# A change to a kernel

A Trainium2 kernel in Tile for eight cores. Each change is traced through the code before it is run; then its result is given, and at the end why.

## The inputs

From the reference program:

~~~python
D_MODEL = 2048
BATCH = 1
SEQ = 256
DEPTH = 2
N_EVEN = (DEPTH + 1) // 2
N_ODD = DEPTH // 2
D_FF = 256 * ((8 * D_MODEL + 3 * 256 - 1) // (3 * 256))
A_WIDTH = D_MODEL
A_CHUNK = 128
A_GROUP = 128
A_HEADS = A_WIDTH // A_GROUP
B_HEAD_DIM = 64
B_WIDTH = D_MODEL
B_HEADS = B_WIDTH // B_HEAD_DIM
B_GROUPS = 4
B_HPG = B_HEADS // B_GROUPS
B_STATE = 128
B_CONV = 4
B_CHUNK = 128
B_CONV_CH = B_WIDTH + 2 * B_GROUPS * B_STATE
AB_IN = 2 * A_WIDTH + B_WIDTH + B_CONV_CH + B_HEADS
AB_MIX = A_WIDTH + B_WIDTH
ATT_HEAD_DIM = 128
N_ATT_HEADS = D_MODEL // ATT_HEAD_DIM
D_HEADS = N_ATT_HEADS // 4
C_HEADS = N_ATT_HEADS - D_HEADS
C_WIDTH = C_HEADS * ATT_HEAD_DIM
D_WIDTH = D_HEADS * ATT_HEAD_DIM
CD_IN = 3 * (C_WIDTH + D_WIDTH)
CD_MIX = C_WIDTH + D_WIDTH
C_QBLOCK = 128
MOBA_BLOCK = 256
MOBA_TOPK = 3
MOBA_QSUB = 32
kernel_name = "hybrid_gmlp_ssd_stickbreak_moba_block"
~~~

The reference program's inputs, by name, type and shape, before any split over the cores:

~~~text
x: bfloat16 [1, 256, 2048]
c: bfloat16 [1, 2048]
norm_mix_g: bfloat16 [2, 2048]
norm_ffn_g: bfloat16 [2, 2048]
ada_w: bfloat16 [2, 2048, 12288]
ada_b: bfloat16 [2, 12288]
ffn_w_gate: bfloat16 [2, 2048, 5632]
ffn_w_up: bfloat16 [2, 2048, 5632]
ffn_w_down: bfloat16 [2, 5632, 2048]
ab_w_in: bfloat16 [1, 2048, 9248]
ab_w_out: bfloat16 [1, 4096, 2048]
gm_ln_g: bfloat16 [1, 2048]
gm_ln_b: bfloat16 [1, 2048]
gm_w_s: bfloat16 [1, 16, 128, 128]
gm_b_s: bfloat16 [1, 16, 128]
ssd_conv_w: bfloat16 [1, 4, 3072]
ssd_conv_b: bfloat16 [1, 3072]
ssd_dt_bias: bfloat16 [1, 32]
ssd_a_log: bfloat16 [1, 32]
ssd_d: bfloat16 [1, 32]
ssd_norm_g: bfloat16 [1, 2048]
cd_w_in: bfloat16 [1, 2048, 6144]
cd_w_out: bfloat16 [1, 2048, 2048]
moba_q_norm_g: bfloat16 [1, 128]
moba_k_norm_g: bfloat16 [1, 128]
~~~

## The kernel

This version passes the check below. Parts that the changes do not touch are left out, as marked.

~~~python
import numpy as np
import concourse.bass as bass
from concourse import mybir
BF = mybir.dt.bfloat16
F32 = mybir.dt.float32
ALU = mybir.AluOpType
AF = mybir.ActivationFunctionType
AX = mybir.AxisListType
G8 = [list(range(8))]
AXES = ("core_a", "core_b", "hbm")
D = 2048
EPS = 1e-6
NEG_BIG = -1e30
NAD = 6
SCALE = 128 ** -0.5
def input_shard_spec():
    return {
        "ffn_w_gate": (None, None, AXES),
        "ffn_w_up": (None, None, AXES),
        "ffn_w_down": (None, AXES, None),
        "cd_w_out": (None, AXES, None),
        "gm_w_s": (None, AXES, None, None),
# ... lines 23 to 33 left out
def kernel(tc, ins, outs):
    nc = tc.nc
    sp, act, dve, pe, pool_e = nc.sync, nc.scalar, nc.vector, nc.tensor, nc.gpsimd
    from contextlib import ExitStack
    es = ExitStack()
    with es:
# ... lines 40 to 44 left out
        def C(name, shape, dt=F32):
            return cst.tile(shape, dt, name=name)
        ALIAS = {"nsq": "sq", "xb": "vn", "fin": "vn2", "negt": "dg", "w_t": "vT", "wtt": "vsq",
# ... lines 48 to 50 left out
        ONE = {"xc", "cvt", "vT", "vsq", "guT", "szT", "xtok", "cbm", "xdt", "xw", "Ssb", "yo", "ytok", "yT", "yz", "ysq", "yzg",
               "yb", "vtk", "vn2", "ya2", "zt", "vn"}
        def W(name, shape, dt=F32):
            tag = ALIAS.get(name, name)
            return wk.tile(shape, dt, name=name, tag=tag, bufs=1 if tag in ONE else 2)
        def MM(name):
            return pmm.tile([128, 512], F32, name=name, tag="mm")
        def SM(name, shape=(128, 512), dt=F32):
            return psm.tile(list(shape), dt, name=name, tag="sm")
        pid = sp.partition_id()
        sp256 = sp.snap(pid * 256)
        sp128g = sp.snap((pid // 2) * 128)
        isd = pid // 6
# ... lines 64 to 69 left out
        def wdma(out, in_, cost=0.8):
            i = sp.dma_start(out=out, in_=in_)
            tot = 0.0
            for j in range(len(last) - 1, -1, -1):
                tot += last[j][1]
                if tot >= 2.9:
                    tc.add_manual_dep(i.ins, last[j][0].ins.name,
                                      mybir.DependencyInfo(mybir.DependencyClass.Sync, mybir.DependencyReason.DATA),
                                      reason="pace")
                    break
            last.append((i, cost))
            for _ in range(1):
                if small:
                    small.pop(0)()
            return i
        def wa(name):
            return wp.tile([128, 2048], BF, name=name, tag="wa", bufs=14)
        def wd(name):
            return wp.tile([128, 2048], BF, name=name, tag="wd", bufs=NAD)
        def kview(w2d):
            return w2d.rearrange("(k p) n -> p k n", p=128)
# ... lines 91 to 96 left out
        act.dma_start(out=V1[14:16, :], in_=ins["norm_ffn_g"][:, :])
        sp.dma_start(out=V1[0:12, :], in_=ins["ada_b"].rearrange("l (c d) -> (l c) d", c=6)[:, bass.ds(sp256, 256)])
        def later(out, in_):
            small.append(lambda: sp.dma_start(out=out, in_=in_))
        V2 = W("V2", [12, 256], BF)
        dve.memset(V2[:], 0.0)
        later(V2[0:1, :], ins["ssd_norm_g"][:, :])
        later(V2[1:5, :], ins["ssd_conv_w"][0][:, bass.ds(sp256, 256)])
        later(V2[11:12, 0:128], ins["moba_q_norm_g"][:, :])
        cbr = C("cbr", [1, 512], BF)
        later(cbr[:, 0:256], ins["ssd_conv_b"][:, bass.ds(sp256, 256)])
        for j in range(2):
            cs = slice(128 * j, 128 * j + 128)
# ... lines 110 to 124 left out
        for r in range(8):
            s_ = 1.0 if r >= 6 else 0.0
            tab[r] = [s_, 1 - s_, -(1 - s_) / 2, (1 - s_) / 2 + s_, s_ / 128, s_ * EPS + 1 - s_, 0, 0]
        seltab = nc.inline_tensor(tab, name="seltab")
        SEL = C("SEL", [128, 8])
        later(SEL[:], seltab[bass.ds(pid, 1), :].broadcast_to([128, 8]))
        ones_f = C("ones_f", [128, 128])
        dve.memset(ones_f[:], 1.0)
        id_f = C("id_f", [128, 128])
        pool_e.affine_select(out=id_f[:], in_=ones_f[:], pattern=[[-1, 128]], compare_op=ALU.is_equal,
                             fill=0.0, base=0, channel_multiplier=1)
        tri_f = C("tri_f", [128, 128])
        pool_e.affine_select(out=tri_f[:], in_=ones_f[:], pattern=[[1, 128]], compare_op=ALU.is_ge,
                             fill=0.0, base=0, channel_multiplier=-1)
        tri2 = C("tri2", [128, 128])
        pool_e.affine_select(out=tri2[:], in_=ones_f[:], pattern=[[-1, 128]], compare_op=ALU.is_ge,
                             fill=0.0, base=0, channel_multiplier=1)
        id_b = C("id_b", [128, 128], BF)
        tri_b = C("tri_b", [128, 128], BF)
        dve.tensor_copy(out=tri_b[:], in_=tri_f[:])
        dve.tensor_copy(out=id_b[:], in_=id_f[:])
        onec = C("onec", [128, 2], BF)
        dve.memset(onec[:], 1.0)
        one_row = C("one_row", [1, 128], BF)
        dve.memset(one_row[:], 1.0)
        mhalf = C("mhalf", [128, 4])
        dve.memset(mhalf[:], -0.5)
        L = {}
        def kview(w2d):
            return w2d.rearrange("(k p) n -> p k n", p=128)
        def load256(src, off, name, alloc):
            t = []
            for q in range(2):
                w = alloc(name)
                v = w[:].rearrange("p (k n) -> p k n", k=8)
                for e in range(2):
                    wdma(v[:, 4 * e:4 * e + 4, :], src[:, 8 * q + 4 * e:8 * q + 4 * e + 4, bass.ds(off, 256)])
                t.append(w)
            return t
        def ada_load(l, c):
            L["ada", l, c] = load256(kview(ins["ada_w"][l]), sp256 + c * 2048, "ada", wd)
        def gu_load(l):
            t = []
            gv = kview(ins["ffn_w_gate"][l])
            uv = kview(ins["ffn_w_up"][l])
            for q in range(8):
                w = wp.tile([128, 2, 1408], BF, name="wg", tag="wg", bufs=8)
                wdma(w[:, :, 0:704], gv[:, 2 * q:2 * q + 2, :], 1.1)
                wdma(w[:, :, 704:1408], uv[:, 2 * q:2 * q + 2, :], 1.1)
                t.append(w)
            L["gu", l] = t
        def down_load(l):
            t = []
            for i in range(6):
                w = wa("wdn")
                if i == 0:
                    wdma(w[64:128, :], ins["ffn_w_down"][l][0:64, :])
                else:
                    wdma(w[:], ins["ffn_w_down"][l][128 * i - 64:128 * i + 64, :], 1.6)
                t.append(w)
            L["down", l] = t
        ada_load(0, 1)
        ada_load(0, 0)
        abw = kview(ins["ab_w_in"][0])
        L["xs"] = load256(abw, sp256 + 6144, "abw", wa)
        t = []
        for q in range(2):
            w = wa("abw")
            v = w[:].rearrange("p (k s n) -> p k s n", k=8, s=2)
            for s_ in range(2):
                wdma(v[:, :, s_, :], abw[:, 8 * q:8 * q + 8, bass.ds(sp128g + 8192 + 512 * s_, 128)], 1.5)
            t.append(w)
        L["bc"] = t
        wdt = C("wdt", [128, 16, 4], BF)
        wdma(wdt[:], abw[:, :, bass.ds(sp4 + 9216, 4)])
        L["v"] = load256(abw, sp256 + 2048, "abw", wa)
        L["u"] = load256(abw, sp256, "abw", wa)
        L["z"] = load256(abw, sp256 + 4096, "abw", wa)
        L["about"] = []
        for kt in range(4):
            w = wa("abo")
            off = (2048 if kt >= 2 else 0) + 128 * (kt % 2)
            wdma(w[:], ins["ab_w_out"][0][bass.ds(sp256 + off, 128), :], 1.6)
            L["about"].append(w)
        while small:
            small.pop(0)()
        for c in (2, 4, 3):
            ada_load(0, c)
        gu_load(0)
        down_load(0)
        ada_load(0, 5)
        for c in (1, 0):
            ada_load(1, c)
        cdw = kview(ins["cd_w_in"][0])
        L["k"] = load256(cdw, cdk + 1536, "cdw", wa)
        L["q"] = load256(cdw, cdq, "cdw", wa)
        L["vv"] = load256(cdw, cdv + 3072, "cdw", wa)
        L["cdout"] = []
        for i in range(2):
            w = wa("cdo")
            wdma(w[:], ins["cd_w_out"][0][128 * i:128 * i + 128, :], 1.6)
            L["cdout"].append(w)
        for c in (2, 4, 3):
            ada_load(1, c)
        gu_load(1)
        down_load(1)
        ada_load(1, 5)
        ugf, ug, rd, lnx, ybx = [], [], [], [], []
        for h in range(2):
            ugf.append(C(f"ug{h}", [128, 8, 130]))
            ug.append(ugf[h][:].bitcast(BF))
            rd.append(C(f"rd{h}", [128, 8, 256], BF))
        lnx = [C("lnx", [128, 8, 4])]
        ybx = [C("ybx", [128, 8, 2])]
        cc = es.enter_context(tc.collective(replica_groups=G8, sems=22,
                                            shared_outs=[t_[:] for t_ in ugf + rd + lnx + ybx]))
        es.enter_context(tc.manual_schedule(engines={mybir.EngineType.PE, mybir.EngineType.Pool, mybir.EngineType.DVE,
                                                   mybir.EngineType.Activation}))
        sem_i = [0]
        def send(dst, src, **kw):
            s_ = cc.sems[sem_i[0]]
            sem_i[0] += 1
            inc = cc.remote_dma_broadcast_einops(dst, src, remote_sem=s_, **kw)
            cc.wait_inc(s_, inc, acquire=[dst])
        def take(gen, n):
            for _ in range(n):
                if next(gen, "end") == "end":
                    return
                yield
        def weave(dense, *sides):
            sides = list(sides)
            for _ in dense:
                for g in list(sides):
                    if next(g, "end") == "end":
                        sides.remove(g)
        def drain(*gens):
            gens = list(gens)
            while gens:
                for g in list(gens):
                    if next(g, "end") == "end":
                        gens.remove(g)
        def seq(*gens):
            for g in gens:
                yield from g
        pc = SM("pc", [128, 512], BF)
        pe.transpose(pc[:, 0:16], cT[:], id_b[0:16, 0:16])
        cact = C("cact", [128, 16], BF)
        cth = C("cth", [128, 16])
        chf = C("chf", [128, 16])
        act.preload_act_table_set("gelu_apprx_tanh_and_others")
        act.activation(out=cth[:], in_=pc[:, 0:16], func=AF.Tanh, scale=0.5)
        dve.tensor_scalar(out=chf[:], in0=pc[:, 0:16], scalar1=0.5, scalar2=None, op0=ALU.mult)
        dve.scalar_tensor_tensor(out=cact[:], in0=cth[:], scalar=1.0, in1=chf[:], op0=ALU.add, op1=ALU.mult)
        vec1 = C("vec1", [128, 2, 16])
        pv = SM("pv", [128, 512], BF)
        for j in range(2):
            pe.transpose(pv[:, 16 * j:16 * j + 16], V1[:, 128 * j:128 * j + 128], id_b[0:16, 0:16])
        dve.tensor_copy(out=vec1[:], in_=pv[:, 0:32].rearrange("p (j n) -> p j n", j=2))
        xo = C("xo", [128, 2, 256])
        for h in range(2):
            px = SM("px", [128, 512], BF)
            for j in range(2):
                pe.transpose(px[:, 128 * j:128 * j + 128], xt[:, h, 128 * j:128 * j + 128], id_b[:])
            dve.tensor_copy(out=xo[:, :, 128 * h:128 * h + 128],
                            in_=px[:, 0:256].rearrange("p (j t) -> p j t", j=2))
        mods = C("mods", [128, 2, 6, 2])
        gsc = C("gsc", [128, 2, 2, 2])
        gate1 = C("gate1", [128, 2, 2, 2])
        def ada_mm(l, c):
            t = L["ada", l, c]
            ps = SM("pada")
            for j in range(2):
                for k in range(16):
                    pe.matmul(ps[:, j:j + 1], t[k // 8][:, (k % 8) * 256 + 128 * j:(k % 8) * 256 + 128 * j + 128],
                              cact[:, k:k + 1], start=(k == 0), stop=(k == 15))
                yield
            dve.tensor_tensor(out=mods[:, l, c, :].unsqueeze(2), in0=ps[:, 0:2].unsqueeze(2),
                              in1=vec1[:, :, 6 * l + c:6 * l + c + 1], op=ALU.add)
            w = 1 if c >= 3 else 0
            if c % 3 == 1:
                row = 12 + 2 * w + l
                dve.scalar_tensor_tensor(out=gsc[:, l, w, :].unsqueeze(2), in0=mods[:, l, c, :].unsqueeze(2), scalar=1.0,
                                         in1=vec1[:, :, row:row + 1], op0=ALU.add, op1=ALU.mult)
            elif c % 3 == 2:
                dve.tensor_scalar(out=gate1[:, l, w, :], in0=mods[:, l, c, :], scalar1=1.0, scalar2=None, op0=ALU.add)
        def norm_send(l, w, h):
            ts = slice(128 * h, 128 * h + 128)
            payf = W("pay", [128, 130])
            pay = payf[:].bitcast(BF)
            sq = W("nsq", [128, 2, 128], BF)
            dve.tensor_scalar(out=pay[:, 0:128], in0=xo[:, 0, ts], scalar1=gsc[:, l, w, 0:1], scalar2=None, op0=ALU.mult)
            act.activation(out=sq[:], in_=xo[:, :, ts], func=AF.Square)
            act.mul(out=pay[:, 129:257], in_=xo[:, 1, ts], mul=gsc[:, l, w, 1:2])
            for j in range(2):
                dve.tensor_copy(out=pay[:, 129 * j + 128:129 * j + 129], in_=mods[:, l, 3 * w, j:j + 1])
            yield
            ps = SM("pns")
            for j in range(2):
                pe.matmul(ps[:, 0:1], sq[:, j, :], onec[:, 0:1], start=(j == 0), stop=(j == 1))
            dve.tensor_copy(out=payf[:, 129:130], in_=ps[:, 0:1])
            send(ugf[h][:], payf[:], repeat="R p f -> S p R f")
        drain(ada_mm(0, 1))
        drain(ada_mm(0, 0))
        for h in range(2):
            drain(norm_send(0, 0, h))
        vec2 = C("vec2", [128, 2, 12])
        cdiag = C("cdiag", [128, 4, 4, 128], BF)
        h4f = C("h4f", [128, 12])
        an = C("an", [128, 4])
        dskip = C("dskip", [128, 4, 128], BF)
        wT = C("wT", [128, 2, 128], BF)
        half_row = C("half_row", [1, 256], BF)
        dve.memset(half_row[:], 0.5)
        def mixer_consts():
            pv2 = SM("pv2", [128, 512], BF)
            for j in range(2):
                pe.transpose(pv2[:, 16 * j:16 * j + 12], V2[:, 128 * j:128 * j + 128], id_b[0:12, 0:12])
            dve.tensor_copy(out=vec2[:], in_=pv2[:, 0:32].rearrange("p (j n) -> p j n", j=2)[:, :, 0:12])
            for t in range(4):
                for k in range(4):
                    col = vec2[:, t, 1 + k:2 + k] if t < 2 else vec2[:, t - 2, 6 + k:7 + k]
                    dve.tensor_scalar(out=cdiag[:, t, k, :], in0=id_b[:], scalar1=col, scalar2=0.5, op0=ALU.mult,
                                      op1=ALU.mult)
        def mixer_consts2():
            for hd in range(4):
                dve.tensor_scalar(out=dskip[:, hd, :], in0=id_b[:], scalar1=h4f[:, 8 + hd:9 + hd], scalar2=None,
                                  op0=ALU.mult)
            pw = SM("pw", [128, 512], BF)
            for j in range(2):
                pe.transpose(pw[:, 128 * j:128 * j + 128], gws[:, j, :], id_b[:])
            for j in range(2):
                dve.tensor_tensor(out=wT[:, j, :], in0=pw[:, 128 * j:128 * j + 128], in1=tri_f[:], op=ALU.mult)
            yield
        NEGB = C("NEGB", [128, 128], BF)
        gqk = C("gqk", [128, 1])
        zcol = C("zcol", [128, 1])
        def attn_consts():
            t = W("negt", [128, 128])
            dve.scalar_tensor_tensor(out=t[:], in0=id_f[:], scalar=SEL[:, 1:2], in1=tri2[:],
                                     op0=ALU.mult, op1=ALU.subtract)
            dve.tensor_scalar(out=NEGB[:], in0=t[:], scalar1=1.0, scalar2=NEG_BIG, op0=ALU.add, op1=ALU.mult)
            dve.tensor_tensor(out=gqk[:], in0=vec2[:, 0, 11:12], in1=vec2[:, 1, 11:12], op=ALU.mult)
            dve.tensor_scalar(out=gqk[:], in0=gqk[:], scalar1=SEL[:, 0:1], scalar2=SEL[:, 1:2], op0=ALU.mult, op1=ALU.add)
            dve.memset(zcol[:], 0.0)
        def rsq_col(src_ap, n, scale, eps, name):
            t = W(name + "t", [128, n])
            dve.tensor_scalar(out=t[:], in0=src_ap, scalar1=scale, scalar2=eps, op0=ALU.mult, op1=ALU.add)
            r = W(name + "r", [128, n])
            pool_e.tensor_tensor(out=r[:], in0=t[:], in1=mhalf[:, 0:n], op=ALU.pow)
            return r
        def bc_diag(col):
            dg = W("dg", [128, 128])
            dve.tensor_scalar(out=dg[:], in0=id_f[:], scalar1=col, scalar2=None, op0=ALU.mult)
            return dg
        def bc_mm(dg):
            ps = SM("pbc")
            pe.matmul(ps[:, 0:128], ones_f[:], dg[:], start=True, stop=True)
            return ps
        def rs_begin(h):
            ss = W("nss", [128, 1])
            dve.tensor_reduce(out=ss[:], in_=ugf[h][:, :, 129:130].rearrange("p r o -> p (r o)"), axis=AX.X, op=ALU.add)
            r = rsq_col(ss[:], 1, 1.0 / D, EPS, "nr")
            return r, bc_diag(r[:])
        def rs_end(dg):
            ps = bc_mm(dg)
            bc = W("nbc", [128, 128])
            act.copy(out=bc[:], in_=ps[:, 0:128])
            return bc
        def mv(h, k, n=129):
            return ug[h][:, k // 2, 129 * (k % 2):129 * (k % 2) + n]
        def scaled(ps, n, bc):
            pv_ = ps[:, 0:129 * n].rearrange("p (n f) -> p n f", n=n)
            t = W("ev", [128, 3, 128])
            dve.tensor_tensor(out=t[:, 0:n, :], in0=pv_[:, :, 0:128], in1=bc[:].unsqueeze(1).broadcast_to([128, n, 128]),
                              op=ALU.mult)
            sh = W("evs", [128, 3])
            act.copy(out=sh[:, 0:n].unsqueeze(2), in_=pv_[:, :, 128:129])
            return t, sh
        def fin2(ps, bc, out, func=AF.Identity):
            t, sh = scaled(ps, 2, bc)
            for j in range(2):
                act.activation(out=out[:, j, :], in_=t[:, j, :], func=func, bias=sh[:, j:j + 1])
        def proj2(h, wt, name, out):
            ps = MM(name)
            for j in range(2):
                for k in range(16):
                    c0 = (k % 8) * 256 + 128 * j
                    pe.matmul(ps[:, 129 * j:129 * j + 129], wt[k // 8][:, c0:c0 + 128], mv(h, k),
                              start=(k == 0), stop=(k == 15))
                yield
            out.append(ps)
        def out_proj(h, kts, split):
            src = W("a2as", [128, 16, 128], BF)
            banks = [MM("po") for _ in range(4)]
            def mm(g, m, i):
                wt, mvv = kts[i]
                p0 = 64 if mvv.shape[0] == 64 else 0
                c0 = (4 * g + m) * 128
                pe.matmul(banks[g][:, 128 * m:128 * m + 128], wt[p0:128, c0:c0 + 128], mvv,
                          start=(i == 0 and (m == 0 or split == 0)), stop=(i == len(kts) - 1 and (m == 3 or split == 0)))
            for g in range(4):
                for m in range(4):
                    for i in range(split):
                        mm(g, m, i)
                if split:
                    yield
            for g in range(4):
                for m in range(4):
                    for i in range(split, len(kts)):
                        mm(g, m, i)
                o = src[:, 4 * g:4 * g + 4, :].rearrange("p a t -> p (a t)")
                if g % 2 == 0:
                    act.copy(out=o, in_=banks[g][:])
                else:
                    dve.tensor_copy(out=o, in_=banks[g][:])
                yield
            send(rd[h][:].rearrange("p r (j t) -> p r j t", j=2), src[:].rearrange("p (s j) t -> p s j t", j=2),
                 rearrange="R p S j t -> S p R j t")
        def resid(l, w, h):
            ps = SM("pred")
            for r in range(8):
                pe.matmul(ps[:, 0:256], id_b[:], rd[h][:, r, :], start=(r == 0), stop=(r == 7))
            ts = slice(128 * h, 128 * h + 128)
            for j in range(2):
                dve.scalar_tensor_tensor(out=xo[:, j, ts], in0=ps[:, 128 * j:128 * j + 128],
                                         scalar=gate1[:, l, w, j:j + 1], in1=xo[:, j, ts], op0=ALU.mult, op1=ALU.add)
            yield
        def chain(l, w, h, delay):
            for _ in range(delay):
                yield
            yield from resid(l, w, h)
            yield from norm_send(l + w, 1 - w, h)
        S = dict(r=[None] * 2, bc=[None] * 2)
        xraw = C("xraw", [128, 4, 259], BF)
        dve.memset(xraw[:, :, 0:3], 0.0)
        def need(d, *keys):
            while not all(k in d for k in keys):
                yield
        def ab_xs(h):
            S["r"][h], dg = rs_begin(h)
            o = []
            yield from proj2(h, L["xs"], "pxs", o)
            S["bc"][h] = rs_end(dg)
            fin2(o[0], S["bc"][h], xraw[:, 0:2, 3 + 128 * h:131 + 128 * h])
        def ab_bc(h):
            o = []
            yield from proj2(h, L["bc"], "pbc", o)
            fin2(o[0], S["bc"][h], xraw[:, 2:4, 3 + 128 * h:131 + 128 * h])
        def ab_dt():
            dve.tensor_copy(out=h4f[:], in_=h4[:])
            pd = SM("pdt")
            for k in range(16):
                pe.matmul(pd[:, 8:12], mv(0, k)[:, 128:129].broadcast_to([128, 128]), wdt[:, k, :],
                          start=(k == 0), stop=(k == 15))
            dtb2 = W("dtb2", [128, 4])
            dve.tensor_tensor(out=dtb2[:], in0=pd[:, 8:12], in1=h4f[:, 0:4], op=ALU.add)
            for h in range(2):
                for k in range(16):
                    pe.matmul(pd[:, 4 * h:4 * h + 4], mv(h, k, 128), wdt[:, k, :], start=(k == 0), stop=(k == 15))
            dtr = W("dtr", [128, 2, 4])
            for h in range(2):
                dve.scalar_tensor_tensor(out=dtr[:, h, :], in0=pd[:, 4 * h:4 * h + 4], scalar=S["r"][h][:], in1=dtb2[:],
                                         op0=ALU.mult, op1=ALU.add)
            S["dtr"] = dtr
            yield
        def hold(key, name):
            def f(h):
                S[key, h] = []
                yield from proj2(h, L[key], name, S[key, h])
            return f
        ab_v, ab_u = hold("v", "pv1"), hold("u", "pu")
        vT = W("vT", [128, 2, 2, 128], BF)
        vsq = W("vsq", [128, 2, 2, 128], BF)
        gu = W("guT", [128, 2, 2, 128], BF)
        sz = W("szT", [128, 2, 2, 128], BF)
        def ab_v_act():
            for h in range(2):
                fin2(S["v", h][0], S["bc"][h], vT[:, h], AF.Gelu_apprx_tanh)
            act.activation(out=vsq[:], in_=vT[:], func=AF.Square)
            S["vsq"] = True
            return
            yield
        def ab_u_act():
            for h in range(2):
                fin2(S["u", h][0], S["bc"][h], gu[:, h], AF.Gelu_apprx_tanh)
            S["gu"] = True
            return
            yield
        def ab_z(h):
            o = []
            yield from proj2(h, L["z"], "pz", o)
            zt = W("zt", [128, 2, 128])
            t, sh = scaled(o[0], 2, S["bc"][h])
            dve.tensor_tensor(out=t[:, 0:2, :], in0=t[:, 0:2, :], in1=sh[:, 0:2].unsqueeze(2).broadcast_to([128, 2, 128]),
                              op=ALU.add)
            act.activation(out=zt[:], in_=t[:, 0:2, :], func=AF.Tanh, scale=0.5)
            dve.scalar_tensor_tensor(out=sz[:, h], in0=zt[:], scalar=1.0, in1=t[:, 0:2, :], op0=ALU.add, op1=ALU.mult)
            S["sz", h] = True
        def ssd():
            yield from need(S, "dtr")
            xc = W("xc", [128, 4, 256], BF)
            cvt = W("cvt", [128, 4, 256], BF)
            for b in range(2):
                pcv = SM("pcv")
                for t in (2 * b, 2 * b + 1):
                    o = pcv[:, 256 * (t % 2):256 * (t % 2) + 256]
                    for k in range(4):
                        pe.matmul(o, cdiag[:, t, k, :], xraw[:, t, k:k + 256], start=(k == 0), stop=False)
                    pe.matmul(o, cbr[:, 128 * t:128 * t + 128], half_row[:], start=False, stop=True)
                o = cvt[:, 2 * b:2 * b + 2, :].rearrange("p t n -> p (t n)")
                act.activation(out=o, in_=pcv[:], func=AF.Tanh)
# ... lines 536 to 563 left out
            for h in range(2):
                ts = slice(128 * h, 128 * h + 128)
                pe.matmul(pcb[:, ts], xc[:, 2, ts], xc[:, 3, ts], start=True, stop=True)
            cbm = W("cbm", [128, 2, 128], BF)
            dve.tensor_tensor(out=cbm[:], in0=pcb[:, 0:256].rearrange("p (h t) -> p h t", h=2),
# ... lines 569 to 577 left out
            M = [None, None]
# ... lines 579 to 618 left out
            for h in range(2):
                for hd in range(4):
                    cs = slice(256 * h + 64 * hd, 256 * h + 64 * hd + 64)
                    pe.matmul(py[:, cs], M[h][:, hd, :], xdt[:, h, hd, :], start=True, stop=False)
                    pe.matmul(py[:, cs], dskip[:, hd, :], xtok[:, cs], start=False, stop=True)
            ytok = W("ytok", [128, 512], BF)
            dve.tensor_copy(out=ytok[:, 0:256], in_=py[:, 0:256])
# ... lines 626 to 641 left out
            for h in range(2):
                yield from need(S, ("sz", h))
                dve.scalar_tensor_tensor(out=yz[:, h], in0=yT[:, h], scalar=0.5, in1=sz[:, h], op0=ALU.mult, op1=ALU.mult)
                act.activation(out=ysq[:, h], in_=yz[:, h], func=AF.Square)
# ... lines 646 to 668 left out
        def gmlp():
            yield from need(S, "vsq")
            yield
            ps = SM("plns")
# ... lines 673 to 706 left out
            yield
            yield from need(S, "gu")
            pm = SM("pmix")
            for h in range(2):
                for j in range(2):
                    cs = slice(128 * j, 128 * j + 128)
                    o = pm[:, 256 * h + 128 * j:256 * h + 128 * j + 128]
                    pe.matmul(o, vn[:, h, cs], wT[:, j, :], start=True, stop=False)
                    pe.matmul(o, one_row[:], bs[:, cs], start=False, stop=True)
            ya = W("ya2", [128, 2, 2, 128], BF)
            dve.tensor_tensor(out=ya[:].rearrange("p h j t -> p (h j t)"), in0=pm[:],
                              in1=gu[:].rearrange("p h j t -> p (h j t)"), op=ALU.mult)
            S["ya"] = ya
        def ab_out(h):
            kts = [(L["about"][j], S["ya"][:, h, j, :]) for j in range(2)]
            kts += [(L["about"][2 + j], S["yb"][:, h, j, :]) for j in range(2)]
            yield from out_proj(h, kts, 2)
        acts = [None, None]
        GROUPS = ((0, 1, 2), (5, 6, 7), (3, 4), (8, 9, 10))
        def up_evac(h, tiles, ps, bc, sg, a):
            n = len(tiles)
            t, sh = scaled(ps, n, bc)
            for i, c in enumerate(tiles):
                if c <= 5:
                    act.activation(out=sg[64:128, c, :], in_=t[0:64, i, :], func=AF.Silu, bias=sh[0:64, i:i + 1])
                if c <= 4:
                    act.activation(out=sg[0:64, c + 1, :], in_=t[64:128, i, :], func=AF.Silu, bias=sh[64:128, i:i + 1])
                if c >= 5:
                    p0 = 64 if c == 5 else 0
                    dve.scalar_tensor_tensor(out=a[p0:128, c - 5, :], in0=t[p0:128, i, :], scalar=sh[p0:128, i:i + 1],
                                             in1=sg[p0:128, c - 5, :], op0=ALU.add, op1=ALU.mult)
        def ffn_up(l, h, kouter):
            r, dg = rs_begin(h)
            bc = None
            sg = W("sgt", [128, 6, 128], BF)
            a = W("act", [128, 6, 128], BF)
            acts[h] = a
            def mm(ps, i, c, k, start, stop):
                pe.matmul(ps[:, 129 * i:129 * i + 129], L["gu", l][k // 2][:, k % 2, 128 * c:128 * c + 128], mv(h, k),
                          start=start, stop=stop)
            if kouter:
                banks = [MM("pgu") for _ in range(4)]
                for k in range(16):
                    for ps, tiles in zip(banks, GROUPS):
                        for i, c in enumerate(tiles):
                            mm(ps, i, c, k, k == 0 and i == 0, k == 15 and i == len(tiles) - 1)
                    if k == 3:
                        bc = rs_end(dg)
                    if k % 2 == 1:
                        yield
                for ps, tiles in zip(banks, GROUPS):
                    up_evac(h, tiles, ps, bc, sg, a)
            else:
                for tiles in GROUPS:
                    ps = MM("pgu")
                    for i, c in enumerate(tiles):
                        for k in range(16):
                            mm(ps, i, c, k, k == 0, k == 15)
                        if i < len(tiles) - 1:
                            yield
                    if bc is None:
                        bc = rs_end(dg)
                    up_evac(h, tiles, ps, bc, sg, a)
                    yield
        def ffn_down(l, h):
            kts = [(L["down", l][i], acts[h][64 if i == 0 else 0:128, i, :]) for i in range(6)]
            yield from out_proj(h, kts, 3)
        kall = C("kall", [128, 2, 256], BF)
        vtok = [C(f"vtok{h}", [128, 2, 128], BF) for h in range(2)]
        A = [dict(), dict()]
        def cd_proj(h):
            s = A[h]
            ts = slice(128 * h, 128 * h + 128)
            r, dg = rs_begin(h)
            o = []
            yield from proj2(h, L["k"], "pk", o)
            bc = rs_end(dg)
            qk = W("qk", [128, 4, 128], BF)
            fin2(o[0], bc, qk[:, 2:4, :])
            yield from proj2(h, L["q"], "pq", o)
            fin2(o[1], bc, qk[:, 0:2, :])
            sq = W("qksq", [128, 4, 128], BF)
            act.activation(out=sq[:], in_=qk[:], func=AF.Square)
            s["sq"], s["qk"] = sq, qk
            yield from proj2(h, L["vv"], "pvv", o)
            vr = W("vraw", [128, 2, 128], BF)
            fin2(o[2], bc, vr)
            s["vr"] = vr
        def attn(h):
            s = A[h]
            ts = slice(128 * h, 128 * h + 128)
            yield from need(s, "sq")
            yield
            ps = SM("pqs")
# ... lines 801 to 803 left out
            qsc, qsh, qsn = W("qsc", [128, 2]), W("qsh", [128, 2]), W("qsn", [128, 2])
            dve.tensor_scalar(out=qsn[:], in0=r4[:, 0:2], scalar1=-SCALE, scalar2=None, op0=ALU.mult)
            dve.tensor_scalar(out=qsc[:], in0=r4[:, 0:2], scalar1=SCALE, scalar2=None, op0=ALU.mult)
            dve.tensor_scalar(out=qsh[:], in0=r4[:, 0:2], scalar1=0.5 * SCALE, scalar2=None, op0=ALU.mult)
            dgs = [bc_diag(r4[:, 2 + i:3 + i]) for i in range(2)]
            yield
            for i in range(2):
                pb = bc_mm(dgs[i])
                dve.scalar_tensor_tensor(out=kall[:, i, ts], in0=s["qk"][:, 2 + i, :], scalar=gqk[:], in1=pb[:, 0:128],
                                         op0=ALU.mult, op1=ALU.mult)
            yield from need(s, "vr")
            pt = SM("pvt2", [128, 512], BF)
            for i in range(2):
                pe.transpose(pt[:, 128 * i:128 * i + 128], s["vr"][:, i, :], id_b[:])
            act.copy(out=vtok[h][:].rearrange("p i t -> p (i t)"), in_=pt[:, 0:256])
            K = 128 * (h + 1)
            pls = []
            for i in range(2):
                pl = SM("plog")
                pls.append(pl)
                pe.matmul(pl[:, 0:K], s["qk"][:, i, :], kall[:, i, 0:K], start=True, stop=False)
                pe.matmul(pl[:, K - 128:K], id_b[:], NEGB[:], start=False, stop=True)
            th = W("keep", [128, 2, 256])
            mx = W("mx", [128, 2])
            e_t = W("e_t", [128, 2, 256])
            sm = W("smx", [128, 2])
            for i in range(2):
                act.activation(out=th[:, i, 0:K], in_=pls[i][:, 0:K], func=AF.Tanh, scale=qsh[:, i:i + 1])
                dve.tensor_reduce(out=mx[:, 1 - i:2 - i], in_=pls[1 - i][:, 0:K], axis=AX.X, op=ALU.max)
            nmx = W("nmx", [128, 2])
            dve.scalar_tensor_tensor(out=nmx[:], in0=mx[:], scalar=-1e20, in1=qsn[:], op0=ALU.max, op1=ALU.mult)
            for i in range(2):
                act.activation(out=e_t[:, i, 0:K], in_=pls[i][:, 0:K], func=AF.Exp, scale=qsc[:, i:i + 1],
                               bias=nmx[:, i:i + 1], accum_out=sm[:, i:i + 1])
            R = W("R", [128, 2, 260])
            dve.memset(R[:, :, K:K + 1], 1.0)
            dve.tensor_scalar(out=th[:, :, 0:K], in0=th[:, :, 0:K], scalar1=SEL[:, 2:3], scalar2=SEL[:, 3:4],
                              op0=ALU.mult, op1=ALU.add)
            zb = zcol[:].broadcast_to([128, K])
            for i in range(2):
                dve.tensor_tensor_scan(out=R[:, i, 0:K][:, ::-1], data0=th[:, i, 0:K][:, ::-1], data1=zb, initial=1.0,
                                       op0=ALU.mult, op1=ALU.add)
            dve.tensor_scalar(out=sm[:], in0=sm[:], scalar1=SEL[:, 1:2], scalar2=None, op0=ALU.add)
            dve.reciprocal(out=sm[:], in_=sm[:])
            dve.tensor_scalar(out=sm[:], in0=sm[:], scalar1=SEL[:, 0:1], scalar2=None, op0=ALU.mult)
            dve.tensor_tensor(out=th[:, :, 0:K], in0=R[:, :, 1:K + 1], in1=R[:, :, 0:K], op=ALU.subtract)
            w_t = W("w_t", [128, 2, 256], BF)
            wv = w_t[:, :, 0:K]
            for i in range(2):
                dve.scalar_tensor_tensor(out=wv[:, i, :], in0=e_t[:, i, 0:K], scalar=sm[:, i:i + 1], in1=th[:, i, 0:K],
                                         op0=ALU.mult, op1=ALU.add)
            for _ in range(5):
                yield
            pt = SM("pwt", [128, 512], BF)
            nb = h + 1
            for i in range(2):
                for b in range(nb):
                    o = (i * nb + b) * 128
                    pe.transpose(pt[:, o:o + 128], wv[:, i, 128 * b:128 * b + 128], id_b[:])
            wtt = W("wtt", [128, 512], BF)
            dve.tensor_copy(out=wtt[:, 0:256 * nb], in_=pt[:, 0:256 * nb])
            yield
            po = SM("pyo2")
            for i in range(2):
                for b in range(nb):
                    o = (i * nb + b) * 128
                    pe.matmul(po[:, 128 * i:128 * i + 128], vtok[b][:, i, :], wtt[:, o:o + 128],
                              start=(b == 0), stop=(b == nb - 1))
            y = W("yat", [128, 2, 128], BF)
            act.copy(out=y[:].rearrange("p i t -> p (i t)"), in_=po[:, 0:256])
            s["y"] = y
        def cd_out(h):
            yield from out_proj(h, [(L["cdout"][i], A[h]["y"][:, i, :]) for i in range(2)], 0)
        def final(h, delay):
            for _ in range(delay):
                yield
            yield from resid(1, 1, h)
            xb = W("xb", [128, 2, 128], BF)
            dve.tensor_copy(out=xb[:], in_=xo[:, :, 128 * h:128 * h + 128])
            yield
            pf = SM("pfin", [128, 512], BF)
            for j in range(2):
                pe.transpose(pf[:, 128 * j:128 * j + 128], xb[:, j, :], id_b[:])
            fin = W("fin", [128, 128])
            act.copy(out=fin[:].bitcast(BF), in_=pf[:, 0:256])
            send(ugf[h][:, :, 0:128], fin[:], repeat="R p f -> S p R f")
            sp.dma_start(out=outs[0][0][128 * h:128 * h + 128, :].rearrange("p (r f) -> p r f", r=8),
                         in_=ug[h][:, :, 0:256])
        def take(gen, n):
            for _ in range(n):
                if next(gen, "end") == "end":
                    return
                yield
        mixer_consts()
        sd, gm = ssd(), gmlp()
        weave(seq(ab_xs(0), ab_xs(1), ab_bc(0), ab_bc(1), ab_dt(), mixer_consts2()))
        weave(seq(ab_v(0), ab_v(1)), sd)
        while "exp" not in S:
            next(sd)
        act.preload_act_table_set("gelu_apprx_tanh_and_others")
        weave(seq(ab_v_act(), ab_u(0), ab_u(1), ab_u_act()), sd)
        weave(seq(ab_z(0), ab_z(1), ada_mm(0, 2), ada_mm(0, 4), ada_mm(0, 3)), sd, gm)
        drain(gm)
        o0 = ab_out(0)
        weave(take(o0, 4), sd)
        while "yb" not in S:
            next(sd, None)
        drain(o0)
        c0, c1 = chain(0, 0, 0, 3), chain(0, 0, 1, 1)
        weave(ab_out(1), c0)
        drain(c0)
        def ffn_stage(l, n1, n0, f):
            act.preload_act_table_set("silu_and_others")
            weave(ffn_up(l, 0, False), n1)
            drain(n1)
            weave(ffn_down(l, 0))
            weave(ffn_up(l, 1, False), f, n0)
            weave(ffn_down(l, 1), f, n0)
        f = seq(ada_mm(0, 5), ada_mm(1, 1), ada_mm(1, 0))
        c0 = chain(0, 1, 0, 5)
        ffn_stage(0, c1, c0, f)
        drain(f, c0)
        attn_consts()
        act.preload_act_table_set("exp_and_others")
        a0, a1 = attn(0), attn(1)
        c1 = chain(0, 1, 1, 1)
        weave(cd_proj(0), c1)
        drain(c1)
        f = seq(ada_mm(1, 2), ada_mm(1, 4), ada_mm(1, 3))
        weave(take(a0, 4))
        weave(cd_proj(1), a0)
        drain(a0)
        weave(cd_out(0), a1)
        c0 = chain(1, 0, 0, 6)
        weave(f, a1, c0)
        drain(a1)
        c1 = chain(1, 0, 1, 1)
        weave(cd_out(1), c0)
        drain(c0)
        f0 = final(0, 5)
        ffn_stage(1, c1, f0, ada_mm(1, 5))
        drain(f0)
        drain(final(1, 0))
~~~

## The check

Each version is built for the chip and then run in the instruction-level simulator with its race detector on. The run must end, and the outputs must be finite and agree with the reference within bounds. A version can fail by a data race, a semaphore race, a deadlock, NaN or inf, wrong values, a read of memory that it has not written, or a refusal by the build. The simulator fills memory that was never written with NaN and refuses most reads of bytes that still belong to an earlier tile. Tile gives a tile its slot at its first write; tiles of one tag take their slots in the order in which the code first writes them, while other ready work may be reordered; a deadlock over slots is found when the kernel is built. The race detector takes semaphore waits and drains, with what follows from them, as order. Queue order serves between TensorE's matmuls and transposes, except in the row-tile case below; on another engine it does not order a compute instruction's write after an earlier compute instruction's read, whatever the distance. It also counts as data races, when nothing orders them, two engines on one PSUM bank and 32-partition quadrant, reads included; two matmuls from different row tiles of one tiling mode into one bank and quadrant; and two Pool instructions in which different Q7 cores both read or both write the same 16 partitions, the cores being counted from each operand's start partition. A wait on an engine's compute instruction covers its earlier compute instructions. Most reads of SBUF or PSUM bytes last written under another tensor's name are refused, padding included.

## Change 1, to the kernel above

~~~diff
--- before.py
+++ after.py
@@ -198,8 +198,8 @@
         wdt = C("wdt", [128, 16, 4], BF)
         wdma(wdt[:], abw[:, :, bass.ds(sp4 + 9216, 4)])
         L["v"] = load256(abw, sp256 + 2048, "abw", wa)
+        L["z"] = load256(abw, sp256 + 4096, "abw", wa)
         L["u"] = load256(abw, sp256, "abw", wa)
-        L["z"] = load256(abw, sp256 + 4096, "abw", wa)
         L["about"] = []
         for kt in range(4):
             w = wa("abo")
@@ -314,9 +314,10 @@
             sq = W("nsq", [128, 2, 128], BF)
             dve.tensor_scalar(out=pay[:, 0:128], in0=xo[:, 0, ts], scalar1=gsc[:, l, w, 0:1], scalar2=None, op0=ALU.mult)
             act.activation(out=sq[:], in_=xo[:, :, ts], func=AF.Square)
-            act.mul(out=pay[:, 129:257], in_=xo[:, 1, ts], mul=gsc[:, l, w, 1:2])
+            dve.tensor_scalar(out=pay[:, 129:257], in0=xo[:, 1, ts], scalar1=gsc[:, l, w, 1:2], scalar2=None, op0=ALU.mult)
             for j in range(2):
                 dve.tensor_copy(out=pay[:, 129 * j + 128:129 * j + 129], in_=mods[:, l, 3 * w, j:j + 1])
+            yield
             yield
             ps = SM("pns")
             for j in range(2):
@@ -422,9 +423,17 @@
                 c0 = (4 * g + m) * 128
                 pe.matmul(banks[g][:, 128 * m:128 * m + 128], wt[p0:128, c0:c0 + 128], mvv,
                           start=(i == 0 and (m == 0 or split == 0)), stop=(i == len(kts) - 1 and (m == 3 or split == 0)))
+            if split and kts[0][1].shape[0] == 64:
+                for g in range(4):
+                    for m in range(4):
+                        mm(g, m, 0)
+                yield
+                lo = 1
+            else:
+                lo = 0
             for g in range(4):
                 for m in range(4):
-                    for i in range(split):
+                    for i in range(lo, split):
                         mm(g, m, i)
                 if split:
                     yield
@@ -448,11 +457,10 @@
             for j in range(2):
                 dve.scalar_tensor_tensor(out=xo[:, j, ts], in0=ps[:, 128 * j:128 * j + 128],
                                          scalar=gate1[:, l, w, j:j + 1], in1=xo[:, j, ts], op0=ALU.mult, op1=ALU.add)
-            yield
         def chain(l, w, h, delay):
             for _ in range(delay):
                 yield
-            yield from resid(l, w, h)
+            resid(l, w, h)
             yield from norm_send(l + w, 1 - w, h)
         S = dict(r=[None] * 2, bc=[None] * 2)
         xraw = C("xraw", [128, 4, 259], BF)
@@ -877,7 +885,7 @@
         def final(h, delay):
             for _ in range(delay):
                 yield
-            yield from resid(1, 1, h)
+            resid(1, 1, h)
             xb = W("xb", [128, 2, 128], BF)
             dve.tensor_copy(out=xb[:], in_=xo[:, :, 128 * h:128 * h + 128])
             yield
@@ -901,8 +909,9 @@
         while "exp" not in S:
             next(sd)
         act.preload_act_table_set("gelu_apprx_tanh_and_others")
-        weave(seq(ab_v_act(), ab_u(0), ab_u(1), ab_u_act()), sd)
-        weave(seq(ab_z(0), ab_z(1), ada_mm(0, 2), ada_mm(0, 4), ada_mm(0, 3)), sd, gm)
+        weave(seq(ab_v_act(), ab_z(0)), sd)
+        weave(seq(ab_z(1), ab_u(0), ab_u(1), ab_u_act()), sd, gm)
+        weave(seq(ada_mm(0, 2), ada_mm(0, 4), ada_mm(0, 3)), sd, gm)
         drain(gm)
         o0 = ab_out(0)
         weave(take(o0, 4), sd)
@@ -916,13 +925,14 @@
             act.preload_act_table_set("silu_and_others")
             weave(ffn_up(l, 0, False), n1)
             drain(n1)
-            weave(ffn_down(l, 0))
-            weave(ffn_up(l, 1, False), f, n0)
-            weave(ffn_down(l, 1), f, n0)
+            weave(ffn_down(l, 0), f)
+            drain(f)
+            weave(ffn_up(l, 1, False), n0)
+            weave(ffn_down(l, 1), n0)
         f = seq(ada_mm(0, 5), ada_mm(1, 1), ada_mm(1, 0))
-        c0 = chain(0, 1, 0, 5)
+        c0 = chain(0, 1, 0, 4)
         ffn_stage(0, c1, c0, f)
-        drain(f, c0)
+        drain(c0)
         attn_consts()
         act.preload_act_table_set("exp_and_others")
         a0, a1 = attn(0), attn(1)
@@ -930,10 +940,9 @@
         weave(cd_proj(0), c1)
         drain(c1)
         f = seq(ada_mm(1, 2), ada_mm(1, 4), ada_mm(1, 3))
-        weave(take(a0, 4))
         weave(cd_proj(1), a0)
         drain(a0)
-        weave(cd_out(0), a1)
+        drain(cd_out(0))
         c0 = chain(1, 0, 0, 6)
         weave(f, a1, c0)
         drain(a1)
~~~

### Trace

1. Hunks in order.
 - Loads: `L["z"]` is loaded before `L["u"]` (tag "wa", 14 slots).
 - `norm_send`: the ACT `mul` into `pay[:, 129:257]` becomes a DVE `tensor_scalar`, and one `yield` is added before `pns`.
 - `out_proj`: for a 64-partition first operand, the sixteen i=0 matmuls go first over four "mm" banks, with a `yield`; then `range(lo, split)`.
 - `resid`: its `yield` goes, so it is a plain function; `chain` and `final` call it directly.
 - Mixer schedule: z(0) moves beside `ab_v_act`; z(1), u(0), u(1) follow with `gm`; then the three `ada_mm`.
 - `ffn_stage`: `f` runs beside `ffn_down(l, 0)` and is drained; delay 5 becomes 4; `f` leaves the later drain.
 - Attention: the four early steps of `a0` go, and `cd_out(0)` runs without `a1`.

2. Loads. First writes under "wa" run xs 2, bc 2, v 2, z 2, u 2, abo 4 = 14, so the ring is exactly full. `down_load(0)` takes 6, freed by xs, bc and v; then k, q, vv take 6, freed by z, u and two abo. PE now uses z before u, matching the load order. `ab_z` and `hold("u")` take tiles by key, so no weight changes meaning. Each later load waits on PE work that does not need that load. The number of `wdma` calls is unchanged, so the pops from `small` are too.

3. `norm_send` operands. `pay` is the bf16 view of 130 float32 words, 260 elements. Element 129 starts at byte 258, a multiple of 2, which the Trainium skill's SBUF page allows for bf16. `xo[:, 1, ts]` and `gsc[:, l, w, 1:2]` are float32 in SBUF on 128 partitions. Columns 0–127, 128, 129–256, 257 and word 129 (258–259) are all still written before `send`. The neighbouring DVE copies go to 128 and 257, disjoint. `xo[:, 1, ts]` gains a DVE reader before a later DVE write, which queue order alone would not cover; Tile records it as a write-after-read on `xo` and gives the wait. The value is the same product.

4. `resid`. Is it still iterated anywhere printed? Its two callers now call it plainly, so its body executes. `chain` still yields delay + 2 times: one from `resid` gone, one in `norm_send` added. PE reads `rd[h]` under the acquire of `send`.

5. `out_proj`, split = 3, six kts. i=0 has `acts[h][64:128, 0, :]`, p0 = 64. For bank g, m=0 i=0 carries start and clears the whole bank on four quadrants; m=1..3 i=0 have no start, find clear bits and overwrite. Then i=1,2 add, then i=3,4,5; stop comes at i=5, m=3. Every (g, m, i) occurs once: 16 + 32 + 48 = 96. Could two row tiles meet in a bank? All K=64 matmuls use the same row tile at 64; the rest are full 128-row mode, so no two row tiles of one mode arise. No side beside `ffn_down` takes an "mm" bank, and the four `pgu` banks before it have their readers earlier in the code. For `ab_out` and `cd_out`, lo = 0 leaves the old order.

6. Mixer schedule. `ab_out` evaluates `S["yb"]` at its first step, so does `sd` get enough steps? Before: 4 (u) + 10 = 14 steps after "exp". Now: 2 (z0) + 6 (z1, u0, u1) + 6 (ada) = 14. "sz" for half 0 is ready after 2 instead of 6, half 1 after 4 instead of 8, so `sd` stalls no longer than before. `gm` may now poll `need(S, "gu")`, but "gu" is set at the end of the second weave, so `gm` is complete by the end of `drain(gm)`. Held "mm" banks: v0, v1 are consumed by `ab_v_act` before z; u0, u1 are held until `ab_u_act`; that is two at a time plus z in turn. The middles of `ssd` and `gmlp` and part of `ALIAS` are left out; nothing printed is broken by the shift.

7. `ffn_stage`. `gate1[:, 0, 1]` is written by `ada_mm(0, 5)`, and `gsc[:, 1, 0]`, `mods[:, 1, 0]` by the next two; all are drained before `ffn_up(0, 1)`, where `c0` reaches `resid` on its fifth call. Stage 1 drains `ada_mm(1, 5)` before `f0`. Loads: "wd" has 6 slots, three pairs; (0,5) needs (0,2) released, (1,1) needs (0,4), (1,0) needs (0,3), (1,5) needs (1,2), all consumed earlier. The (1,5) load is traced after `gu_load(1)` and `down_load(1)`, which wait for `ffn_up(0, 1)` and `ffn_down(0, 1)`, also earlier. No cycle.

8. Cross-core reuse. A `norm_send` into remote `ugf[0]` follows `resid` on `rd[0]` from every core; each core's send there follows its own uses of `ug[0]` through the activations. Likewise a send into `rd[h]` follows every core's `norm_send`, which follows `resid`. Order is unchanged, as is the count of sends against 22 semaphores.

9. `a0` beside `cd_proj(1)`. `rs_begin(1)` writes dg A; after dense yield 2, `a0` writes dg B and C. Tag "dg" has two slots, so C waits for A's reader, `bc_mm(A)` in `rs_end`, later in the code. Is that a cycle? C sits on DVE; `bc_mm(A)` sits on PE behind the `pqs` matmuls, which need ACT's `sq` and no DVE work after C. Its operand A is written already, and its "sm" slot comes from tiles read before C. PE proceeds, A is released, C follows. A stall only. `need(s, "vr")` is already satisfied for half 0, and "qk", "qksq", "vraw" have two slots for two halves unless a hidden alias shrinks them.

10. `a1` beside `f`. Step 3 of `a1` takes pb, pb, pvt2 and two plog while one `pada` is open until its later DVE read. Does "sm" run out? At once: pada plus two plog, as the pb and pvt2 readers come before or within that step and do not need pada. Three slots suffice with allocation from the free pool; the `psm` size is in a left-out line. `c0` has spent its six delays when `f` ends, and `cd_out(1)`'s four steps cover its three remaining calls.

11. `final`. `xb` and the transposes follow `resid`; only one yield fewer.

12. Weighing. No certain fault was found. The riskiest new access is the third "dg" write of step 9, closed by `ps = bc_mm(dg)` in `rs_end`, which PE reaches independently of it. Left-out aliases and pool sizes leave some slot-deadlock risk. The forecast is a pass.

Verdict before the run: it passes the check (chance of passing: 84 in 100).

### Result

The version passed the check.

## Why change 1 passed

A near version read memory that it had not written, or went out of bounds:

~~~text
concourse.bass_interp.WorkerFailure: Worker process crashed during simulation: 1 (exit code 1), 2 (exit code 1), 3 (exit code 1), 4 (exit code 1)
Worker 1 raised RuntimeError: Attempt to read data for sbuf tensor mods_402 (id: 111) accessed memory that's uninitialized
(The other workers' errors are in this exception's `raised`, and on stderr.)
~~~

From that version to this one:

~~~diff
--- before.py
+++ after.py
@@ -926,11 +926,12 @@
             weave(ffn_up(l, 0, False), n1)
             drain(n1)
-            weave(ffn_down(l, 0))
-            weave(ffn_up(l, 1, False), f, n0)
-            weave(ffn_down(l, 1), f, n0)
+            weave(ffn_down(l, 0), f)
+            drain(f)
+            weave(ffn_up(l, 1, False), n0)
+            weave(ffn_down(l, 1), n0)
         f = seq(ada_mm(0, 5), ada_mm(1, 1), ada_mm(1, 0))
-        c0 = chain(0, 1, 0, 5)
+        c0 = chain(0, 1, 0, 4)
         ffn_stage(0, c1, c0, f)
-        drain(f, c0)
+        drain(c0)
         attn_consts()
         act.preload_act_table_set("exp_and_others")
~~~

The change takes the `yield` out of `resid`, so one call of `chain` now runs both `resid` and the first part of `norm_send(1, 0, 0)`, which reads `mods[:, l, 3 * w, j:j + 1]`, that is `mods[:, 1, 0]`. `ada_mm(1, 0)` writes that column. It is third in `f`, and each `ada_mm` yields twice, so the write comes on the seventh call of `f`.

In the near version `f` and `n0` advance together beside `ffn_up(l, 1, False)`, and `chain(0, 1, 0, 5)` reads on its sixth call, one trip before the write. That fits the message, "sbuf tensor mods_402 ... uninitialized"; the message names only the tensor, but every other printed read of `mods` comes after its write, which leaves this column. By the sixth trip `gate1[:, 0, 1]` (third call) and `gsc[:, 1, 0]` (fifth) are already written.

Here `weave(ffn_down(l, 0), f)` gives `f` nine trips, of which it needs seven, and `drain(f)` would finish any rest before `n0` starts, so the delay of 4 no longer matters to `mods`. In the kernel before the change, `resid`'s `yield` put the read on the seventh call, after `f` in the same trip.

The rule comes from the code and the check: a generator's writes must be issued before the reads that use them; Tile orders only accesses in the order the code makes them.

On a chip. No chip run of this version is shown, and a pass in the simulator leaves that open.

The trace in hindsight. The forecast was right. Step 7 decided it: it says the writes of `gate1[:, 0, 1]`, `gsc[:, 1, 0]` and `mods[:, 1, 0]` "are all drained before `ffn_up(0, 1)`", and `c0` reaches `resid` on its fifth call, which is right. Recounted: 16 + 32 + 48 = 96 matmuls, 14 steps of `sd` before and after, delay + 2 yields of `chain`. Step 12 ranked the third "dg" write as the riskiest access, while the near version broke at the `mods` read; step 7 had closed that read without counting the seven calls of `f`. Steps 6, 9 and 10 rested partly on left-out lines (`ssd`, `ALIAS`, the size of `psm`); the pass settles their slot doubts.

To carry over. When a `yield` is removed from a generator woven beside the one that writes its inputs, count on which call each reads or writes the shared tensor, and look for a `drain` that makes the count irrelevant.
